# Expert-weight splitting in the MoE loop moved from whole units to half units, with four half-size slots for the rounded part

A Trainium2 kernel in raw Bass, reviewed for correctness before it was run.

## The reference

~~~python
import math
import jax, jax.numpy as jnp
from jax import lax
import numpy as np
D_MODEL = 2048
BATCH = 1
SEQ = 256
DEPTH = 1
DEC_BATCH = 1
DEC_SEQ = 32
PAST_LEN = 128
CHUNK = 64
N_META = 16
D_RNN = 2560
N_RNN_BLOCKS = 16
RNN_BLOCK = D_RNN // N_RNN_BLOCKS
CONV_W = 4
LRU_C = 8.0
N_HEADS_M = 8
DV_M = D_MODEL // N_HEADS_M
DQK_M = DV_M // 2
HQK = N_HEADS_M * DQK_M
HV = N_HEADS_M * DV_M
N_GROUPS = 4
EXPERTS_PER_GROUP = 4
N_EXPERTS = N_GROUPS * EXPERTS_PER_GROUP
TOP_K_IN_GROUP = 2
D_EXPERT = 512
IN_SIZES = (D_RNN, D_RNN, HQK, HQK, HV, HV, 2 * N_HEADS_M, D_MODEL, D_MODEL)
N_IN = 2 * D_RNN + 2 * HQK + 2 * HV + 2 * N_HEADS_M + 2 * D_MODEL
EPS = 1e-6
kernel_name = "hawk_mlstm_hmoe_streaming_step"
F32 = jnp.float32
def rmsnorm(x, w):
    xf = x.astype(F32)
    xf = xf * lax.rsqrt(jnp.mean(xf * xf, axis=-1, keepdims=True) + EPS)
    return (xf * w.astype(F32)).astype(x.dtype)
def rglru_branch(xr, gr, conv_buf, h0, conv_w, conv_b, a_w, a_b, x_w, x_b, lam):
    B, L, _ = xr.shape
    xp = jnp.concatenate([conv_buf.astype(xr.dtype), xr], axis=1)
    xc = conv_b.astype(xr.dtype) + conv_w[0] * xp[:, 0:L]
    for j in range(1, CONV_W):
        xc = xc + conv_w[j] * xp[:, j:j + L]
    new_buf = xp[:, L:]
    xb = xc.reshape(B, L, N_RNN_BLOCKS, RNN_BLOCK)
    r = jax.nn.sigmoid((jnp.einsum('blnc,ncd->blnd', xb, a_w).reshape(B, L, D_RNN) + a_b).astype(F32))
    i = jax.nn.sigmoid((jnp.einsum('blnc,ncd->blnd', xb, x_w).reshape(B, L, D_RNN) + x_b).astype(F32))
    log_a = -LRU_C * r * jax.nn.softplus(-lam.astype(F32))
    a = jnp.exp(log_a)
    u = jnp.sqrt(-jnp.expm1(2.0 * log_a)) * (i * xc.astype(F32))
    u = u.at[:, 0].add(a[:, 0] * h0.astype(F32))
    def combine(left, right):
        a1, b1 = left
        a2, b2 = right
        return a1 * a2, a2 * b1 + b2
    _, h = lax.associative_scan(combine, (a, u), axis=1)
    y = jax.nn.gelu(gr.astype(F32)) * h
    return y.astype(xr.dtype), new_buf, h[:, -1]
def mlstm_block(q, k, v, li, lf, C0, n0, m0):
    L = q.shape[1]
    b = jnp.cumsum(lf.astype(F32), axis=1).transpose(0, 2, 1)
    ig = li.astype(F32).transpose(0, 2, 1)
    m0 = m0.astype(F32)
    C0 = C0.astype(F32)
    n0 = n0.astype(F32)
    qf, kf, vf = q.astype(F32), k.astype(F32), v.astype(F32)
    causal = jnp.tril(jnp.ones((L, L), dtype=bool))
    log_w = jnp.where(causal, b[..., :, None] - b[..., None, :] + ig[..., None, :], -jnp.inf)
    log_inter = b + m0[..., None]
    m = jnp.maximum(log_inter, jnp.max(log_w, axis=-1))
    w_intra = jnp.exp(log_w - m[..., None])
    w_inter = jnp.exp(log_inter - m)
    s = jnp.einsum('bthk,bshk->bhts', qf, kf) * w_intra
    num = jnp.einsum('bhts,bshv->bthv', s, vf) + jnp.einsum('bht,bthk,bhkv->bthv', w_inter, qf, C0)
    den = jnp.sum(s, axis=-1) + w_inter * jnp.einsum('bthk,bhk->bht', qf, n0)
    denom = jnp.maximum(jnp.abs(den), jnp.exp(-m))
    h = num / denom.transpose(0, 2, 1)[..., None]
    m_end = m[..., -1]
    w_end = jnp.exp(b[..., -1:] - b + ig - m_end[..., None])
    decay = jnp.exp(b[..., -1] + m0 - m_end)
    C_new = decay[..., None, None] * C0 + jnp.einsum('bhs,bshk,bshv->bhkv', w_end, kf, vf)
    n_new = decay[..., None] * n0 + jnp.einsum('bhs,bshk->bhk', w_end, kf)
    return h, (C_new, n_new, m_end)
def mlstm_sequence(q, k, v, li, lf, C0, n0, m0, n_lead):
    h_lead, st = mlstm_block(q[:, :n_lead], k[:, :n_lead], v[:, :n_lead],
                             li[:, :n_lead], lf[:, :n_lead], C0, n0, m0)
    rest = q.shape[1] - n_lead
    if rest == 0:
        return h_lead, st
    n_blk = rest // CHUNK
    def to_blocks(a):
        a = a[:, n_lead:]
        a = a.reshape(a.shape[0], n_blk, CHUNK, *a.shape[2:])
        return jnp.moveaxis(a, 1, 0)
    def step(carry, blk):
        h, carry = mlstm_block(*blk, *carry)
        return carry, h
    blocks = (to_blocks(q), to_blocks(k), to_blocks(v), to_blocks(li), to_blocks(lf))
    st, hs = lax.scan(step, st, blocks)
    hs = jnp.moveaxis(hs, 0, 1).reshape(q.shape[0], rest, *hs.shape[3:])
    return jnp.concatenate([h_lead, hs], axis=1), st
def hier_moe(x, w_rg, b_rg, w_re, b_re, w_g, w_u, w_d):
    B, L, D = x.shape
    xf = x.reshape(B * L, D)
    g_logits = (xf @ w_rg + b_rg).astype(F32)
    g_prob = jax.nn.softmax(g_logits, axis=-1)
    g_idx = jnp.argmax(g_logits, axis=-1)
    g_w = jnp.max(g_prob, axis=-1, keepdims=True)
    e_logits = (xf @ w_re + b_re).astype(F32).reshape(-1, N_GROUPS, EXPERTS_PER_GROUP)
    e_in = jnp.einsum('tge,tg->te', e_logits, jax.nn.one_hot(g_idx, N_GROUPS, dtype=F32))
    top_v, top_i = lax.top_k(e_in, TOP_K_IN_GROUP)
    top_w = jax.nn.softmax(top_v, axis=-1) * g_w
    eid = g_idx[:, None] * EXPERTS_PER_GROUP + top_i
    gates = jnp.sum(jax.nn.one_hot(eid, N_EXPERTS, dtype=F32) * top_w[..., None], axis=1)
    out = jnp.zeros((B * L, D), F32)
    for e in range(N_EXPERTS):
        hdn = jax.nn.silu(xf @ w_g[e]) * (xf @ w_u[e])
        out = out + gates[:, e:e + 1] * (hdn @ w_d[e]).astype(F32)
    return out.astype(x.dtype).reshape(B, L, D)
def trunk_layer(x, conv_buf, h0, C0, n0, m0, n_lead, p):
    B, L, _ = x.shape
    xn = rmsnorm(x, p['norm1_w'])
    proj = xn @ p['w_in']
    cuts = []
    acc = 0
    for s in IN_SIZES[:-1]:
        acc += s
        cuts.append(acc)
    xr, gr, q, k, v, og, gif, mg_r, mg_m = jnp.split(proj, cuts, axis=-1)
    y_r, conv_new, h_new = rglru_branch(xr, gr, conv_buf, h0, p['conv_w'], p['conv_b'],
                                        p['rg_a_w'], p['rg_a_b'], p['rg_x_w'], p['rg_x_b'], p['rg_lambda'])
    q = q.reshape(B, L, N_HEADS_M, DQK_M)
    k = k.reshape(B, L, N_HEADS_M, DQK_M) * (DQK_M ** -0.5)
    v = v.reshape(B, L, N_HEADS_M, DV_M)
    gif = gif.astype(F32) + p['b_gates'].astype(F32)
    li = gif[..., :N_HEADS_M]
    lf = jax.nn.log_sigmoid(gif[..., N_HEADS_M:])
    hm, (C_new, n_new, m_new) = mlstm_sequence(q, k, v, li, lf, C0, n0, m0, n_lead)
    hm = hm * lax.rsqrt(jnp.mean(hm * hm, axis=-1, keepdims=True) + EPS)
    hm = hm * p['mlstm_norm_w'].astype(F32).reshape(N_HEADS_M, DV_M)
    y_m = (hm.reshape(B, L, HV) * jax.nn.sigmoid(og.astype(F32))).astype(x.dtype)
    mix = jax.nn.sigmoid(mg_r) * (y_r @ p['w_proj_rnn']) + jax.nn.sigmoid(mg_m) * (y_m @ p['w_proj_mlstm'])
    x = x + mix @ p['w_out']
    x = x + hier_moe(rmsnorm(x, p['norm2_w']), p['w_router_group'], p['b_router_group'],
                     p['w_router_expert'], p['b_router_expert'],
                     p['w_exp_gate'], p['w_exp_up'], p['w_exp_down'])
    dt = x.dtype
    return x, (conv_new.astype(dt), h_new.astype(dt), C_new.astype(dt), n_new.astype(dt), m_new.astype(dt))
def setup_inputs(seed: int = 0) -> dict:
    key = jax.random.key(seed)
    ks = jax.random.split(key, 40)
    def nrm(k, shape, s):
        return s * jax.random.normal(k, shape, F32)
    u = jax.random.uniform(ks[20], (DEPTH, D_RNN), F32, 0.9, 0.999)
    a0 = u ** (1.0 / LRU_C)
    rg_lambda = jnp.log(a0) - jnp.log1p(-a0)
    b_i = nrm(ks[21], (DEPTH, N_HEADS_M), 0.1)
    b_f = jnp.linspace(3.0, 6.0, N_HEADS_M, dtype=F32)[None] + nrm(ks[22], (DEPTH, N_HEADS_M), 0.1)
    return {
        "x_prompt": nrm(ks[0], (BATCH, SEQ, D_MODEL), 1.0),
        "x_sample": nrm(ks[1], (DEC_BATCH, DEC_SEQ, D_MODEL), 1.0),
        "state_rglru_conv": nrm(ks[2], (DEPTH, DEC_BATCH, CONV_W - 1, D_RNN), 1.0),
        "state_rglru_h": nrm(ks[3], (DEPTH, DEC_BATCH, D_RNN), 0.5),
        "state_mlstm_C": nrm(ks[4], (DEPTH, DEC_BATCH, N_HEADS_M, DQK_M, DV_M), 0.05),
        "state_mlstm_n": nrm(ks[5], (DEPTH, DEC_BATCH, N_HEADS_M, DQK_M), 0.05),
        "state_mlstm_m": nrm(ks[6], (DEPTH, DEC_BATCH, N_HEADS_M), 0.5),
        "meta_tokens": nrm(ks[7], (N_META, D_MODEL), 1.0),
        "norm1_w": 1.0 + nrm(ks[8], (DEPTH, D_MODEL), 0.02),
        "w_in": nrm(ks[9], (DEPTH, D_MODEL, N_IN), D_MODEL ** -0.5),
        "b_gates": jnp.concatenate([b_i, b_f], axis=-1),
        "conv_w": nrm(ks[10], (DEPTH, CONV_W, D_RNN), 0.5),
        "conv_b": nrm(ks[11], (DEPTH, D_RNN), 0.01),
        "rg_a_w": nrm(ks[12], (DEPTH, N_RNN_BLOCKS, RNN_BLOCK, RNN_BLOCK), RNN_BLOCK ** -0.5),
        "rg_a_b": nrm(ks[13], (DEPTH, D_RNN), 0.01),
        "rg_x_w": nrm(ks[14], (DEPTH, N_RNN_BLOCKS, RNN_BLOCK, RNN_BLOCK), RNN_BLOCK ** -0.5),
        "rg_x_b": nrm(ks[15], (DEPTH, D_RNN), 0.01),
        "rg_lambda": rg_lambda,
        "mlstm_norm_w": 1.0 + nrm(ks[16], (DEPTH, HV), 0.02),
        "w_proj_rnn": nrm(ks[17], (DEPTH, D_RNN, D_MODEL), D_RNN ** -0.5),
        "w_proj_mlstm": nrm(ks[18], (DEPTH, HV, D_MODEL), HV ** -0.5),
        "w_out": nrm(ks[19], (DEPTH, D_MODEL, D_MODEL), D_MODEL ** -0.5),
        "norm2_w": 1.0 + nrm(ks[23], (DEPTH, D_MODEL), 0.02),
        "w_router_group": nrm(ks[24], (DEPTH, D_MODEL, N_GROUPS), D_MODEL ** -0.5),
        "b_router_group": nrm(ks[25], (DEPTH, N_GROUPS), 0.01),
        "w_router_expert": nrm(ks[26], (DEPTH, D_MODEL, N_EXPERTS), D_MODEL ** -0.5),
        "b_router_expert": nrm(ks[27], (DEPTH, N_EXPERTS), 0.01),
        "w_exp_gate": nrm(ks[28], (DEPTH, N_EXPERTS, D_MODEL, D_EXPERT), D_MODEL ** -0.5),
        "w_exp_up": nrm(ks[29], (DEPTH, N_EXPERTS, D_MODEL, D_EXPERT), D_MODEL ** -0.5),
        "w_exp_down": nrm(ks[30], (DEPTH, N_EXPERTS, D_EXPERT, D_MODEL), D_EXPERT ** -0.5),
        "norm_f_w": 1.0 + nrm(ks[31], (D_MODEL,), 0.02),
    }
def reference(x_prompt, x_sample, state_rglru_conv, state_rglru_h, state_mlstm_C, state_mlstm_n,
              state_mlstm_m, meta_tokens, norm1_w, w_in, b_gates, conv_w, conv_b, rg_a_w, rg_a_b,
              rg_x_w, rg_x_b, rg_lambda, mlstm_norm_w, w_proj_rnn, w_proj_mlstm, w_out, norm2_w,
              w_router_group, b_router_group, w_router_expert, b_router_expert, w_exp_gate,
              w_exp_up, w_exp_down, norm_f_w):
    B = x_prompt.shape[0]
    dt = x_prompt.dtype
    xp = jnp.concatenate([jnp.broadcast_to(meta_tokens.astype(dt)[None], (B, N_META, D_MODEL)), x_prompt], axis=1)
    xs = x_sample
    n_lead_sample = x_sample.shape[1]
    p_conv, p_h, p_C, p_n, p_m = [], [], [], [], []
    s_conv, s_h, s_C, s_n, s_m = [], [], [], [], []
    for l in range(DEPTH):
        p = dict(norm1_w=norm1_w[l], w_in=w_in[l], b_gates=b_gates[l], conv_w=conv_w[l], conv_b=conv_b[l],
                 rg_a_w=rg_a_w[l], rg_a_b=rg_a_b[l], rg_x_w=rg_x_w[l], rg_x_b=rg_x_b[l],
                 rg_lambda=rg_lambda[l], mlstm_norm_w=mlstm_norm_w[l], w_proj_rnn=w_proj_rnn[l],
                 w_proj_mlstm=w_proj_mlstm[l], w_out=w_out[l], norm2_w=norm2_w[l],
                 w_router_group=w_router_group[l], b_router_group=b_router_group[l],
                 w_router_expert=w_router_expert[l], b_router_expert=b_router_expert[l],
                 w_exp_gate=w_exp_gate[l], w_exp_up=w_exp_up[l], w_exp_down=w_exp_down[l])
        xp, st_p = trunk_layer(xp,
                               jnp.zeros((B, CONV_W - 1, D_RNN), dt),
                               jnp.zeros((B, D_RNN), F32),
                               jnp.zeros((B, N_HEADS_M, DQK_M, DV_M), F32),
                               jnp.zeros((B, N_HEADS_M, DQK_M), F32),
                               jnp.zeros((B, N_HEADS_M), F32),
                               N_META, p)
        xs, st_s = trunk_layer(xs, state_rglru_conv[l], state_rglru_h[l], state_mlstm_C[l],
                               state_mlstm_n[l], state_mlstm_m[l], n_lead_sample, p)
        p_conv.append(st_p[0]); p_h.append(st_p[1]); p_C.append(st_p[2]); p_n.append(st_p[3]); p_m.append(st_p[4])
        s_conv.append(st_s[0]); s_h.append(st_s[1]); s_C.append(st_s[2]); s_n.append(st_s[3]); s_m.append(st_s[4])
    y_prompt = rmsnorm(xp, norm_f_w)[:, N_META:]
    y_sample = rmsnorm(xs, norm_f_w)
    return (y_prompt, y_sample,
            jnp.stack(p_conv), jnp.stack(p_h), jnp.stack(p_C), jnp.stack(p_n), jnp.stack(p_m),
            jnp.stack(s_conv), jnp.stack(s_h), jnp.stack(s_C), jnp.stack(s_n), jnp.stack(s_m))
_drawn_inputs = setup_inputs
def setup_inputs(seed=0):
    import zlib
    import numpy as np
    out = dict(_drawn_inputs(seed))
    spreads = {}
    factors = {'rg_a_b': 23.537,
     'rg_x_b': 8.0,
     'mlstm_norm_w': 4.169,
     'b_router_group': 4.352,
     'b_router_expert': 17.966,
     'norm_f_w': 8.28,
     'norm2_w': 3.421}
    for name, (base, spread) in spreads.items():
        noise = np.random.default_rng([zlib.crc32(name.encode()), seed]).standard_normal(out[name].shape)
        drawn = base * np.exp(spread * noise) if base else spread * noise
        out[name] = __import__('jax').numpy.asarray(drawn.astype(out[name].dtype))
    for name, factor in factors.items():
        out[name] = (out[name] * factor).astype(out[name].dtype)
    return out
~~~

## The kernel before

This version passed the check below.

Parts that the change does not touch are left out, as marked.

~~~python
def build(nc, A, O):
    import concourse.bass as bass
    from concourse import mybir
    from contextlib import ExitStack
    F32, I32, U32, F32R = mybir.dt.float32, mybir.dt.int32, mybir.dt.uint32, mybir.dt.float32r
    ACT, ALU, AX = mybir.ActivationFunctionType, mybir.AluOpType, mybir.AxisListType
    P = 128
    NM, DM = A["meta_tokens"].shape
    NP, NS = A["x_prompt"].shape[1], A["x_sample"].shape[1]
    TP = NM + NP
    T = TP + NS
    DR = A["conv_w"].shape[2]
    CW = A["conv_w"].shape[1]
    NB, RB = A["rg_a_w"].shape[1], A["rg_a_w"].shape[2]
    NH, DQK, DV = A["state_mlstm_C"].shape[2:]
    NG, NE = A["w_router_group"].shape[2], A["w_router_expert"].shape[2]
    EG = NE // NG
    DE = A["w_exp_gate"].shape[3]
    EPS = 1e-6
    KD = DM // P
    KR = DR // P
    KE = DE // P
    TT = [(0, P), (P, P), (2 * P, T - 2 * P)]
    NL = TT[2][1]
    PL = TP - 2 * P
    G = 4
    GT = KR // G
    BG = NB // G
    PADDED = T + 2 * (CW - 1)
    CONV = PADDED - (CW - 1)
    S0 = TP + CW - 1
    SEED = 4
    NEG = -1e30
    C_Q = 2 * DR
    C_V = C_Q + 2 * NH * DQK
    C_OG = C_V + NH * DV
    C_GIF = C_OG + NH * DV
    C_MG = C_GIF + 2 * NH
    CAP = P // 2
    NPAIR = NE // 2
    MAXR = -(-T // CAP)
    ROUND_ROWS = NE * CAP
    SLOTS = MAXR * ROUND_ROWS
# ... lines 44 to 50 left out
    xn2_rows = nc.dram_tensor("xn2_rows", (T, DM), F32)
    slot_token = nc.dram_tensor("slot_token", (SLOTS + P, 1), I32)
    slot_out = nc.dram_tensor("slot_out", (SLOTS, DM), F32)
    ctx = ExitStack()
    with ctx:
        place = {}
        def sb(name, shape, dt=F32):
            place[name] = (nc.sbuf_base + 31) // 32 * 32
            return ctx.enter_context(nc.sbuf_tensor(name, shape, dt))
        def rounded(name, host, at, words):
            return nc.alloc_sbuf_tensor_at(name, [P, words], F32R, offset=place[host] + 4 * at)[:, :]
        def sem(name):
            return ctx.enter_context(nc.semaphore(name))
        def bcast(row):
            return row.partition_broadcast(P)
        UW = KD * 2 * P
        ring = sb("ring", [P, 4, UW])
        XNT = sb("XNT", [P, KD, T])
        OG = sb("OG", [P, KD, T])
        BW = 2 * T + 3 * DV
        HB = sb("HB", [P, NH, BW])
        XG = sb("XG", [P, 2 * KR, PADDED])
# ... lines 73 to 78 left out
        CL = sb("CL", [P, KR])
        wgif = sb("wgif", [P, KD, 2 * NH])
        wrt = sb("wrt", [P, KD, NG + NE])
        AB = sb("AB", [P, GT, CONV])
        ST = sb("ST", [P, 2, CW * KR])
# ... lines 84 to 87 left out
        gates8 = sb("gates8", [NH, 12])
        XGf = XG[:, :, :].rearrange("p a b -> p (a b)")
        HBf = HB[:, :, :].rearrange("p a b -> p (a b)")
        OGf = OG[:, :, :].rearrange("p a b -> p (a b)")
        HALF = 3 * DM
        xtok = XGf[:, 0:HALF].rearrange("p (a b) -> p a b", a=3)
        xntok = XGf[:, HALF:2 * HALF].rearrange("p (a b) -> p a b", a=3)
        vstage = HBf[:, 0:3 * P].rearrange("p (a b) -> p a b", a=3)
        junk = HBf[:, 512:512 + DM]
        HV0 = 2 * T
        bd = [[HB[:, i, HV0 + m * 3 * P:HV0 + (m + 1) * 3 * P] for i in range(GT)] for m in range(2)]
        RT = [HB[:, GT + j // 2, HV0 + (j % 2) * 3 * P:HV0 + (j % 2) * 3 * P + CONV] for j in range(GT)]
        tmp = HB[:, NH - 1, HV0 + 3 * P:HV0 + 3 * P + CONV]
        at = [0]
        def ml(n):
            at[0] += n
            assert at[0] <= KR * PADDED
            return XGf[:, at[0] - n:at[0]]
        negM, expnm = ml(T), ml(T)
        rows0 = at[0]
        kh, qh, vh = ml(T), ml(T), ml(3 * DV)
        DW = T + TP - P - NS + NL
        dw, hh, sq = ml(DW), ml(2 * T), ml(2 * T)
        rd, es, kp, ks = ml(T), ml(T), ml(3 * DQK), ml(DQK)
        c0, cn = ml(DV), ml(2 * DV)
# ... lines 113 to 120 left out
        gidx = sb("gidx", [P, 1], I32)
        RTW = sb("RTW", [P, 6])
        bank = [ctx.enter_context(nc.psum_tensor(f"bank{i}", [P, 512], F32)) for i in range(8)]
        V_N1, V_N2, V_MN, V_CB = 0, KD, 2 * KD, 3 * KD
        V_AB, V_XB, V_LM = V_CB + KR, V_CB + 2 * KR, V_CB + 3 * KR
        V_CW, V_H0, V_CS = P, P + CW * KR, 2 * P
        SC = [(P, 0, TP, 0), (P, TP, TP - P, P), (NL, TP + TP - P, NL, 2 * P)]
        slot_full = [sem(f"slot_full{b}") for b in range(4)]
        groups_done, dve_evac, act_evac = sem("groups_done"), sem("dve_evac"), sem("act_evac")
        dve_steps, act_steps = sem("dve_steps"), sem("act_steps")
        n0b = sq[:, 0:P]
        diag8 = sb("diag8", [NH, 2 * NH])[:, :]
        zeros_i = sb("zeros_i", [P, (SLOTS + P) // P], I32)
        junk2 = HBf[:, 8000:8000 + DM]
        xn2t = HBf[:, KD // 4 * BW:KD // 4 * BW + KD * T].rearrange("p (k t) -> p k t", k=KD)
        rows = HBf[:, 0:DM]
        xs = rounded("xs", "HB", DM, 2 * DM).rearrange("p (k e c) -> p k e c", k=KD, e=2)
        ysb = HBf[:, 3 * DM:5 * DM].rearrange("p (e n) -> p e n", e=2)
        w_raw = [ring[:, b, :] for b in range(4)]
        w_low = [rounded(f"w_low{b}", "ring", b * UW, UW) for b in range(4)]
        XKf = XGf[:, HALF:2 * HALF]
        w_high = [rounded("w_high0", "XNT", 0, UW), rounded("w_high1", "XG", HALF, UW)]
        HC = KE * CAP
        gu = XKf[:, UW:UW + 2 * DE].rearrange("p (a n) -> p a n", a=2)
        sg = XKf[:, UW + 2 * DE:UW + 2 * DE + HC]
        hf = XKf[:, UW + 2 * DE + HC:UW + 2 * DE + 2 * HC]
        hs_high = rounded("hs_high", "XG", HALF + UW + 2 * DE + 2 * HC, HC)
        hs_low = rounded("hs_low", "XG", HALF + UW + 2 * DE + 3 * HC, HC)
        add2 = tri[:, 0:CAP]
        y1 = xntok
        y2 = HBf[:, 0:HALF].rearrange("p (a b) -> p a b", a=3)
        nb2, nbf = OGf[:, 0:DM], OGf[:, DM:2 * DM]
        rt_at = [2 * DM]
        def rt(n, a=3):
            rt_at[0] += a * n
            assert rt_at[0] <= KD * T
            return OGf[:, rt_at[0] - a * n:rt_at[0]].rearrange("p (a n) -> p a n", a=a)
        brt = rt(NG + NE, 1)[:, 0, :]
        gl, el = rt(NG), rt(NE)
        gmx, gkey, goh = rt(1), rt(NG), rt(NG)
# ... lines 161 to 167 left out
        PIECES = []
# ... lines 169 to 174 left out
        TOUCH = {(i, j) for (b_, _, _, i, _) in PIECES for j in range(GT)
                 if j * P < RB * (b_ + 1) and (j + 1) * P > RB * b_}
        BDP = len(PIECES)
        GATE_SEED = GT + 1
        VA_ROWS, VB_ROWS, VC_ROWS = 3 * KD + 4 * KR, CW * KR + KR, (CW - 1) * KR
        NVEC, NPAR = 10, 6
        G_QK = 2 * KR
        G_V = G_QK + 8 * G
        G_MG = G_V + 3 * NH
        G_PR = G_MG + 2 * KD
        G_PM = G_PR + KD
        G_OUT = G_PM + KD
        G_MOE = G_OUT + KD
        TURNS = 2 * KR // 8 + G + 2 + 4 + KD // 4 + 2 * (KD // 8)
        LOADS_MOE = [TURNS] * 4
# ... lines 190 to 219 left out
        head_done = sem("head_done")
        st_t = sem("st_t")
        x2_ready = sem("x2_ready")
        x2_t = sem("x2_t")
        xn2_ready = sem("xn2_ready")
        xn2t_ready = sem("xn2t_ready")
        xn2_t = sem("xn2_t")
        st_ready = sem("st_ready")
        logits = sem("logits")
        chosen = sem("chosen")
        rank_mm = sem("rank_mm")
        rows_gathered = sem("rows_gathered")
        rows_t_done = sem("rows_t_done")
        xgt_ready = sem("xgt_ready")
        h_act = sem("h_act")
        w_split = sem("w_split")
        add2_ready = sem("add2_ready")
        w_rest = sem("w_rest")
        gu_copied = sem("gu_copied")
        gu_summed = sem("gu_summed")
        xs_high = sem("xs_high")
        h_steps = sem("h_steps")
        y_out = sem("y_out")
        y_free = sem("y_free")
        x_loaded = sem("x_loaded")
        ss_init = sem("ss_init")
        ss_done = sem("ss_done")
        var_ready = sem("var_ready")
        std_ready = sem("std_ready")
        lam_abs = sem("lam_abs")
        lam_exp = sem("lam_exp")
        gelu_done = sem("gelu_done")
        gated = sem("gated")
        a_ready = sem("a_ready")
        sq_ready = sem("sq_ready")
        sqrt_done = sem("sqrt_done")
        z_abs = sem("z_abs")
# ... lines 257 to 314 left out
        def _(sp):
            freed = [None] * 4
            def stream(iters, groups, start, unit):
                def load(i, b):
                    dst, src = unit(i, b)
                    sp.dma_start(dst, src).then_inc(slot_full[b], 16)
                for b in range(4):
                    if freed[b] is not None:
                        sp.wait_ge(groups_done, freed[b])
                    load(0, b)
                if iters > 1:
                    with sp.Fori(0, iters - 1) as i:
                        for b in range(4):
                            sp.wait_ge(groups_done, i * (4 * groups) + start + (b + 1) * groups)
                            load(i + 1, b)
                for b in range(4):
# ... lines 331 to 355 left out
            for b in range(4):
                sp.wait_ge(groups_done, freed[b])
                sp.dma_start(unit_view(b, b), expert_unit(slice(0, 1), b)).then_inc(slot_full[b], 16)
            sp.wait_ge(rounds_ready, 1)
            n = sp.value_load(nrounds[0:1, 0:1], min_val=1, max_val=MAXR)
            with sp.Fori(0, n) as r:
                with sp.Fori(0, NPAIR) as q:
                    for u in range(4, 12):
                        sp.wait_ge(groups_done, (r * NPAIR + q) * 12 + (G_MOE + u - 3))
                        sp.dma_start(unit_view(u % 4, u % 6), expert_unit(bass.ds(q * 2 + u // 6, 1), u % 6)
                                     ).then_inc(slot_full[u % 4], 16)
                    nq = (q + 1) % NPAIR
                    for b in range(4):
                        sp.wait_ge(groups_done, (r * NPAIR + q) * 12 + (G_MOE + 8 + b + 1))
                        sp.dma_start(unit_view(b, b), expert_unit(bass.ds(nq * 2, 1), b)).then_inc(slot_full[b], 16)
            for b in range(4):
                wait_apart(sp, rounds_ready, slot_full[b], n * (NPAIR * 3 * 16) + (LOADS_MOE[b] + 1) * 16)
        @block.tensor
        def _(pe):
# ... lines 375 to 390 left out
            def dense(i, turn, jj, evac, seen, rhs, nk=KD, tiles=2):
# ... lines 392 to 397 left out
                for k in range(nk):
                    last = pe.matmul(bank[jj % 4][:, 0:T], w[:, k, c:c + P], rhs(k), start=(k == 0), stop=(k == nk - 1))
                last.then_inc(groups_done, 1)
            def xnt(k):
                return XNT[:, k, :]
# ... lines 403 to 410 left out
            with pe.Fori(0, G) as g:
                for m in range(2):
# ... lines 413 to 416 left out
                    for j in range(GT):
                        pe.wait_ge(gate_evac, g * (2 * GT) + (SEED + m * GT + (1 if j == 4 else 0)))
                        src = [i for i in (j - 1, j, j + 1) if (i, j) in TOUCH]
                        for i in src:
# ... lines 421 to 434 left out
            with pe.Fori(0, 2) as i:
                for b in range(4):
                    pe.wait_ge(slot_full[b], (i + (turn + 1)) * 16)
                    for c, (t, n) in enumerate(TT):
                        jj = b * 3 + c
                        pe.wait_ge(dve_evac, i * 12 + (dve_seen + jj + SEED - 3))
                        for k in range(KD):
                            last = pe.matmul(bank[jj % 4][0:n, 0:2 * P], XNT[:, k, t:t + n],
                                             ring[:, b, k * 2 * P:(k + 1) * 2 * P], start=(k == 0), stop=(k == KD - 1))
                        last.then_inc(groups_done, 1)
            turn += 2
            dve_seen += 24
# ... lines 447 to 529 left out
            for i, (t, n) in enumerate(TT):
                for q in range(KD // 4):
# ... lines 532 to 534 left out
                    for k in range(4 * q, 4 * q + 4):
                        last = pe.transpose(bank[u % 4][0:n, (k % 4) * P:(k % 4 + 1) * P], XNT[:, k, t:t + n], ident[:, :])
                    last.then_inc(x2_t, 1)
            pe.wait_ge(x2_ready, 3 * KD // 4)
# ... lines 539 to 545 left out
            pe.wait_ge(xn2t_ready, KD)
            pe.wait_ge(st_ready, 1)
            R = NG + NE
            for i, (t, n) in enumerate(TT):
                for k in range(KD):
                    last = pe.matmul(bank[4][0:n, i * R:(i + 1) * R], xn2t[:, k, t:t + n], wrt[:, k, :],
                                     start=(k == 0), stop=(k == KD - 1))
            last.then_inc(logits, 1)
            pe.wait_ge(chosen, 1)
            for i, (t, n) in enumerate(TT):
                for j in range(i + 1):
                    m = TT[j][1]
                    pe.matmul(bank[5][0:n, i * NE:(i + 1) * NE], (before if j == i else ones)[0:m, 0:n],
                              picked[0:m, j, :], start=(j == 0), stop=(j == i))
            for j, (_, m) in enumerate(TT):
                last = pe.matmul(bank[6][:, 0:NE], ones[0:m, :], picked[0:m, j, :], start=(j == 0), stop=(j == 2))
            last.then_inc(rank_mm, 1)
            pe.wait_ge(add2_ready, 1)
            pe.wait_ge(rounds_ready, 1)
            nr = pe.value_load(nrounds[0:1, 0:1], min_val=1, max_val=MAXR)
            def gather_transpose(p1):
                pe.wait_ge(rows_gathered, p1 * 16)
                for b in range(4):
                    for c in range(4):
                        k = 4 * b + c
                        last = pe.transpose(bank[b][:, c * P:(c + 1) * P], rows[:, k * P:(k + 1) * P], ident[:, :])
                last.then_inc(rows_t_done, 1)
            gather_transpose(1)
            with pe.Fori(0, nr * NPAIR) as p:
                for e in range(2):
                    if e == 0:
                        pe.wait_ge(xgt_ready, p + 1)
                    for u in range(4):
                        ru, c = 6 * e + u, u // 2
                        pe.wait_ge(w_rest, p * 12 + (ru + 1))
                        if u % 2 == 0:
                            pe.wait_ge(gu_copied, p * 4 + (2 * e + c + 1))
                        for k in range(KD // 2):
                            lhs = xs[:, (u % 2) * (KD // 2) + k, e, :]
                            for part in (w_high[ru % 2], w_low[ru % 4]):
                                last = pe.matmul(bank[4 + c][:, 0:DE], lhs, part[:, k * DE:(k + 1) * DE],
                                                 start=(u % 2 == 0 and k == 0 and part is w_high[ru % 2]),
                                                 stop=(u % 2 == 1 and k == KD // 2 - 1 and part is not w_high[ru % 2]))
                        last.then_inc(groups_done, 1)
                    if e == 1:
                        pe.wait_ge(y_out, p * 2 + 2)
                        gather_transpose(p + 2)
                    pe.wait_ge(h_act, p * 2 + (e + 1))
                    for c in range(2):
                        pe.wait_ge(gu_copied, p * 4 + (2 * e + c + 3))
                        for j in range(KE):
                            last = pe.matmul(bank[6][:, (c * KE + j) * CAP:(c * KE + j + 1) * CAP],
                                             gu[:, c, j * P:(j + 1) * P], add2[:, :], start=True, stop=True)
                    last.then_inc(gu_summed, 1)
                    pe.wait_ge(h_act, p * 2 + (e + 2))
                    if e == 0:
                        pe.wait_ge(y_out, p * 2 + 1)
                    else:
                        pe.wait_ge(xgt_ready, p + 2)
                    for u in range(2):
                        ru = 6 * e + 4 + u
                        pe.wait_ge(w_rest, p * 12 + (ru + 1))
                        for c in range(2):
                            for k in range(KE):
                                cols = slice(k * (DM // 2) + c * DE, k * (DM // 2) + (c + 1) * DE)
                                hh, hl = hs_high[:, k * CAP:(k + 1) * CAP], hs_low[:, k * CAP:(k + 1) * CAP]
                                dst = bank[2 * u + c][0:CAP, 0:DE]
                                pe.matmul(dst, hh, w_high[ru % 2][:, cols], start=(k == 0), stop=False)
                                pe.matmul(dst, hl, w_high[ru % 2][:, cols], start=False, stop=False)
                                last = pe.matmul(dst, hh, w_low[ru % 4][:, cols], start=False, stop=(k == KE - 1))
                        last.then_inc(groups_done, 1)
        @block.scalar
        def _(act):
            own = Steps(act, act_steps)
            def load_x(done):
                split = [(0, NM, P - NM), (P - NM, 0, P), (2 * P - NM, 0, PL)]
                act.dma_start(xtok[0:NM, 0, :], A["meta_tokens"]).then_inc(done, 16)
                for i, (r, p0, n) in enumerate(split):
                    act.dma_start(xtok[p0:p0 + n, i, :], A["x_prompt"][0, r:r + n, :]).then_inc(done, 16)
                act.dma_start(xtok[PL:NL, 2, :], A["x_sample"][0]).then_inc(done, 16)
            load_x(x_loaded)
            def rows_of(name, k):
                return A[name].rearrange("a (k f) -> (a k) f", k=k)
            r = 0
            for name, k in (("norm1_w", KD), ("norm2_w", KD), ("mlstm_norm_w", KD), ("conv_b", KR),
                            ("rg_a_b", KR), ("rg_x_b", KR), ("rg_lambda", KR)):
                act.dma_start(vstage[r:r + k, 0, :], rows_of(name, k)).then_inc(vec_loaded, 16)
                r += k
# ... lines 634 to 650 left out
            act.activation(tmp[:, 0:KR], tmp[:, 0:KR], ACT.Exp, scale=-1.0).then_inc(lam_exp, 1)
            act.sem_inc(act_evac, SEED)
            act.sem_inc(gate_evac, SEED)
            act.wait_ge(dve_evac, SEED + 2 * KR)
            act.activation(XG[:, KR:2 * KR, :], XG[:, KR:2 * KR, :], ACT.Gelu_apprx_tanh).then_inc(gelu_done, 1)
            def group(g, first, dest):
                for m in range(2):
                    for jj in range(4 * m, 4 * m + 4):
                        act.wait_ge(groups_done, g * 8 + (G_QK + first * 8 + jj + 1))
                        act.activation(dest(g, jj), bank[jj % 4][:, 0:T], ACT.Copy).then_inc(act_evac, 1)
                    if m == 0:
                        act.wait_ge(group_done, g + (first + 1))
                    for j in range(GT):
                        act.wait_ge(gate_mm, g * (2 * GT) + (GATE_SEED + first * 2 * GT + m * GT + j + 1))
                        b0 = (V_AB, V_XB)[m] + first * GT + j
                        act.activation(RT[j] if m == 0 else AB[:, j, :], bank[4 + j % 4][:, 0:CONV], ACT.Sigmoid,
                                       bias=vec[:, bass.ds(g * GT + b0, 1)]).then_inc(gate_evac, 1)
                act.wait_ge(gated, g + (first + 1))
# ... lines 669 to 698 left out
            with act.Fori(0, NH // 2) as hp:
                for e in range(2):
                    h = hp * 2 + e
                    h1 = hp * 2 + (e + 1)
                    def merge_tile(j):
                        wait_apart(act, gt_ready, groups_done, hp * 8 + (G_MG + 4 * e + j + 1))
                        act.activation(HB[:, bass.ds(h, 1), j * T:(j + 1) * T].rearrange("p a t -> p (a t)"),
                                       bank[j][:, 0:T], ACT.Copy).then_inc(act_evac, 1)
                    act.wait_ge(pe_kt, h1)
                    act.activation(kh, HB[:, bass.ds(h, 1), T:2 * T].rearrange("p a t -> p (a t)"), ACT.Copy,
# ... lines 709 to 712 left out
                    act.wait_ge(pe_scores, hp * 2 + (e + 2))
                    act.activation(es, bank[6][:, 0:T], ACT.Copy).then_inc(es_ready, 1)
                    act.wait_ge(d_ready, h1)
                    act.activation(small2[:, :], bank[5][:, TP:T], ACT.Exp,
# ... lines 717 to 722 left out
                    act.wait_ge(h_ready, h1)
                    act.activation(sq, hh, ACT.Square).then_inc(sq_h, 1)
                    merge_tile(2)
                    act.wait_ge(vr_ready, h1)
# ... lines 727 to 735 left out
            load_x(xr_loaded)
            act.wait_ge(groups_done, G_OUT)
            act.dma_start(nb2, bcast(A["norm2_w"][0])).then_inc(nb_loaded, 16)
            act.dma_start(nbf, bcast(A["norm_f_w"])).then_inc(nb_loaded, 16)
            act.dma_start(brt[:, 0:NG], bcast(A["b_router_group"][0])).then_inc(nb_loaded, 16)
            act.dma_start(brt[:, NG:NG + NE], bcast(A["b_router_expert"][0])).then_inc(nb_loaded, 16)
            act.wait_ge(x2_ready, 3 * KD // 4)
            act.wait_ge(groups_done, G_MOE)
            for i, (t, n) in enumerate(TT):
                act.activation(junk2[0:n], xtok[0:n, i, :], ACT.Square, accum_out=small[0:n, 9 + i:10 + i]).then_inc(ss2_done, 1)
                act.wait_ge(ss2_done, i + 1)
            act.wait_ge(var2, 1)
            act.activation(small[:, 12:15], small[:, 12:15], ACT.Sqrt).then_inc(std2, 1)
            act.wait_ge(cols_e, 1)
            act.activation(gkey, gkey, ACT.Exp)
            act.activation(ex, ex, ACT.Exp).then_inc(exps_e, 1)
            act.sem_inc(gu_copied, 2)
            act.wait_ge(rounds_ready, 1)
            act.wait_ge(xn2_stored, 16 * 3)
            nr = act.value_load(nrounds[0:1, 0:1], min_val=1, max_val=MAXR)
            def split_weights(p, ru):
                b = ru % 4
                act.wait_ge(slot_full[b], (p * 3 + (ru // 4 + LOADS_MOE[b] + 1)) * 16)
                act.wait_ge(groups_done, p * 12 + (G_MOE + ru - 1))
                act.activation(w_high[ru % 2], w_raw[b], ACT.Copy).then_inc(w_split, 1)
            def split_rows(p1):
                act.wait_ge(rows_t_done, p1)
                for b in range(4):
                    act.activation(xs[:, 4 * b:4 * b + 4, :, 0:CAP],
                                   bank[b][:, :].rearrange("p (k e c) -> p k e c", k=4, e=2), ACT.Copy).then_inc(xs_high, 1)
            def copy_gu(p, e, c):
                act.wait_ge(groups_done, p * 12 + (G_MOE + 6 * e + 2 * c + 2))
                if c == 0:
                    act.wait_ge(gu_summed, p * 2 + (e + 1))
                act.activation(gu[:, c, :], bank[4 + c][:, 0:DE], ACT.Copy).then_inc(gu_copied, 1)
            act.sem_inc(gu_summed, 1)
            split_rows(1)
            split_weights(0, 0)
            with act.Fori(0, nr * NPAIR) as p:
                for e in range(2):
                    for u in range(1, 4):
                        split_weights(p, 6 * e + u)
                    copy_gu(p, e, 0)
# ... lines 779 to 793 left out
        def _(v):
# ... lines 795 to 806 left out
            def root_mean(a, b, n_, ready, rooted):
                v.tensor_scalar(small[:, b:b + 3], small[:, a:a + 3], 1.0 / n_, EPS, ALU.mult, ALU.add).then_inc(ready, 1)
                v.wait_ge(rooted, 1)
            v.sem_inc(cn_ready, 1)
            v.memset(small[:, :], 1.0).then_inc(ss_init, 1)
            v.wait_ge(vec_transposed, 1)
# ... lines 813 to 823 left out
            for k in range(KD):
                v.wait_ge(x_transposed, k + 1)
                v.tensor_scalar(XNT[:, k, :], bank[k % 4][:, 0:T], vec[:, V_N1 + k:V_N1 + k + 1], None, ALU.mult).then_inc(xnt_ready, 1)
            v.wait_ge(lam_exp, 1)
            log1p(tmp[:, 0:KR], tmp[:, KR:2 * KR], tmp[:, 2 * KR:3 * KR], CL[:, :])
# ... lines 829 to 836 left out
            with v.Fori(0, 2 * KR // 8) as i:
                for jj in range(8):
                    v.wait_ge(groups_done, i * 8 + (jj + 1))
                    dst = XG[:, bass.ds(i * 8 + jj, 1), :].rearrange("p a t -> p (a t)")
                    v.tensor_copy(dst[:, CW - 1:CW - 1 + TP], bank[jj % 4][:, 0:TP])
                    v.tensor_copy(dst[:, S0 + CW - 1:PADDED], bank[jj % 4][:, TP:T]).then_inc(dve_evac, 1)
            v.wait_ge(dve_evac, SEED + 2 * KR)
            for c, first in ((0, TP), (1, PADDED - (CW - 1))):
# ... lines 845 to 862 left out
            with v.Fori(0, G) as g:
                own.enter(g, 6 * GT + 1)
                XC = XG[:, bass.ds(g * GT, GT), :]
                YR = XG[:, bass.ds(g * GT + KR, GT), :]
# ... lines 867 to 912 left out
            with v.Fori(0, 2) as i:
                for b in range(4):
                    for c, (t, n) in enumerate(TT):
                        jj = 3 * b + c
                        v.wait_ge(groups_done, i * 12 + (G_V + jj + 1))
                        dst = HB[0:n, bass.ds(i * 4 + b, 1), HV0 + c * DV:HV0 + (c + 1) * DV].rearrange("p a t -> p (a t)")
                        v.tensor_copy(dst, bank[jj % 4][0:n, 0:DV]).then_inc(dve_evac, 1)
            v.wait_ge(gt_mm, 1)
            for i, (t, n) in enumerate(TT):
# ... lines 922 to 926 left out
            with v.Fori(0, NH) as h:
# ... lines 928 to 957 left out
                v.tensor_tensor(hh[:, 0:T], bank[6][:, 0:T], rd, ALU.mult)
                v.tensor_tensor(hh[:, T:2 * T], bank[7][:, 0:T], rd, ALU.mult).then_inc(h_ready, 1)
                v.wait_ge(pe_kt, h + 2)
                for i, (t, n) in enumerate(TT):
# ... lines 962 to 974 left out
                og = OG[:, bass.ds(h * 2, 2), :].rearrange("p a t -> p (a t)")
                v.tensor_tensor(og, og, hh, ALU.mult).then_inc(head_done, 1)
                v.wait_ge(pe_cn, h + 2)
                v.tensor_copy(cn[:, 0:DV], bank[6][:, 0:DV])
# ... lines 979 to 984 left out
            with v.Fori(0, KD // 4) as i:
                v.wait_ge(mg_ready, i + 1)
                for j in range(4):
                    v.wait_ge(groups_done, i * 4 + (G_PR + j + 1))
                    m = HB[:, bass.ds(i, 1), j * T:(j + 1) * T].rearrange("p a t -> p (a t)")
                    v.tensor_tensor(m, m, bank[j][:, 0:T], ALU.mult).then_inc(dve_evac, 1)
            v.wait_ge(dve_evac, SEED + 2 * KR + 24 + KD)
            with v.Fori(0, KD // 8) as i:
                own.enter(i, 8)
                for jj in range(8):
                    b, j = jj // 4, jj % 4
                    v.wait_ge(mg_ready, i * 2 + (KD // 4 + b + 1))
                    v.wait_ge(groups_done, i * 8 + (G_PM + jj + 1))
                    m = HB[:, bass.ds(i * 2 + (KD // 4 + b), 1), j * T:(j + 1) * T].rearrange("p a t -> p (a t)")
                    r_ = HB[:, bass.ds(i * 2 + b, 1), j * T:(j + 1) * T].rearrange("p a t -> p (a t)")
# ... lines 1000 to 1002 left out
            with v.Fori(0, KD // 8) as i:
                for jj in range(8):
                    v.wait_ge(groups_done, i * 8 + (G_OUT + jj + 1))
                    v.tensor_copy(XNT[:, bass.ds(i * 8 + jj, 1), :].rearrange("p a t -> p (a t)"),
                                  bank[jj % 4][:, 0:T]).then_inc(dve_evac, 1)
# ... lines 1008 to 1032 left out
            R = NG + NE
# ... lines 1034 to 1046 left out
            first_max(gl, gkey, gmx, goh)
            step(v.tensor_tensor(gkey, gl, wide_(gmx, NG), ALU.subtract))
            pg = prod.rearrange("p a (g j) -> p (a g) j", g=NG)
            step(v.tensor_tensor(pg, el.rearrange("p a (g j) -> p (a g) j", g=NG),
# ... lines 1051 to 1054 left out
            first_max(e2, ekey, v2, o2)
            v.tensor_tensor(ex, v2, v1, ALU.subtract).then_inc(cols_e, 1)
            for E_, o_ in ((E1, o1), (E2, o2)):
                for i in range(3):
# ... lines 1059 to 1074 left out
            for m in range(1, MAXR):
                step(v.tensor_scalar(slt, rk, float(m * CAP), float(ROUND_ROWS - CAP), ALU.is_ge, ALU.mult))
                step(v.tensor_tensor(sl, sl, slt, ALU.add))
            for c, E_ in enumerate((E1, E2)):
                step(v.tensor_tensor(slt, E_, sl, ALU.mult))
                step(v.tensor_reduce(slf[:, :, c:c + 1], slt, AX.X, ALU.add))
            step(v.tensor_copy(slot_i[:, :, :], slf.rearrange("p a c -> p c a")))
            step(v.tensor_reduce(cmx[:, 0:1], bank[6][:, 0:NE], AX.X, ALU.max))
            step(v.memset(cmx[:, 1:2], 1.0))
            for m in range(1, MAXR):
                step(v.scalar_tensor_tensor(out=cmx[:, 1:2], in0=cmx[:, 0:1], scalar=float(m * CAP), in1=cmx[:, 1:2],
                                            op0=ALU.is_gt, op1=ALU.add))
            v.tensor_copy(nrounds[:, :], cmx[:, 1:2]).then_inc(rounds_ready, 1)
            v.sem_inc(h_act, 1)
            v.sem_inc(y_out, 1)
            v.wait_ge(rounds_ready, 1)
            nr = v.value_load(nrounds[0:1, 0:1], min_val=1, max_val=MAXR)
            def rest_of_weights(p, ru):
                v.wait_ge(w_split, p * 12 + (ru + 1))
                v.tensor_tensor(w_low[ru % 4], w_raw[ru % 4], w_high[ru % 2].bitcast(F32), ALU.subtract).then_inc(w_rest, 1)
            def rest_of_rows(p):
                for b in range(4):
                    v.wait_ge(xs_high, p * 4 + (b + 1))
                    last = v.tensor_tensor(xs[:, 4 * b:4 * b + 4, :, CAP:2 * CAP],
                                           bank[b][:, :].rearrange("p (k e c) -> p k e c", k=4, e=2),
                                           xs[:, 4 * b:4 * b + 4, :, 0:CAP].bitcast(F32), ALU.subtract)
                last.then_inc(xgt_ready, 1)
            for b in range(4):
                v.wait_ge(xs_high, b + 1)
                last = v.tensor_tensor(xs[:, 4 * b:4 * b + 4, :, CAP:2 * CAP],
                                       bank[b][:, :].rearrange("p (k e c) -> p k e c", k=4, e=2),
                                       xs[:, 4 * b:4 * b + 4, :, 0:CAP].bitcast(F32), ALU.subtract)
            last.then_inc(xgt_ready, 1)
            v.wait_ge(w_split, 1)
            v.tensor_tensor(w_low[0], w_raw[0], w_high[0].bitcast(F32), ALU.subtract).then_inc(w_rest, 1)
            with v.Fori(0, nr * NPAIR) as p:
                for e in range(2):
                    for u in range(1, 5):
                        rest_of_weights(p, 6 * e + u)
                    v.wait_ge(silu_done, p * 2 + (e + 1))
                    v.tensor_tensor(hf, sg, bank[6][:, HC:2 * HC], ALU.mult).then_inc(h_steps, 1)
                    v.wait_ge(h_steps, p * 4 + (2 * e + 1))
                    v.tensor_copy(hs_high, hf).then_inc(h_steps, 1)
                    v.wait_ge(h_steps, p * 4 + (2 * e + 2))
                    v.tensor_tensor(hs_low, hf, hs_high.bitcast(F32), ALU.subtract).then_inc(h_act, 1)
                    if e == 1:
                        rest_of_rows(p + 1)
                    rest_of_weights(p, 6 * e + 5)
                    rest_of_weights(p, 6 * e + 6)
                    v.wait_ge(groups_done, p * 12 + (G_MOE + 6 * e + 6))
                    if e == 0:
                        v.wait_ge(y_free, p + 1)
                    for b in range(4):
                        last = v.tensor_copy(ysb[0:CAP, e, b * DE:(b + 1) * DE], bank[b][0:CAP, 0:DE])
                    last.then_inc(y_out, 1)
            v.wait_ge(y_loaded, 16 * 6)
# ... lines 1131 to 1137 left out
            v.wait_ge(fin_sq, 3)
            root_mean(18, 21, DM, fin_var, fin_std)
            step(v.reciprocal(small[:, 0:3], small[:, 21:24]))
            for i, (t, n) in enumerate(TT):
# ... lines 1142 to 1144 left out
        def _(pool):
# ... lines 1146 to 1149 left out
            for e in range(NE):
                pool.memset(kc[:, e:e + 1], float(e * CAP))
            for j in range(EG):
                pool.memset(kc[:, NE + j:NE + j + 1], float(EG - j))
# ... lines 1154 to 1203 left out
            pool.wait_ge(rounds_ready, 1)
            pool.tensor_tensor(add2[:, :], ident[:, 0:CAP], ident[:, CAP:P], ALU.add).then_inc(add2_ready, 1)
            for c in range(2):
                for i, (t, n) in enumerate(TT):
# ... lines 1208 to 1212 left out
            with pool.If(nr > 1):
                step(pool.memset(HBf[:, 2 * DM:3 * DM], 0.0))
                with pool.Fori(0, (SLOTS - ROUND_ROWS) // P) as k:
                    pool.dma_start(slot_out[bass.ds(k * P + ROUND_ROWS, P), :], HBf[:, 2 * DM:3 * DM]).then_inc(rest_zeroed, 16)
                pool.wait_ge(rest_zeroed, (SLOTS - ROUND_ROWS) // P * 16)
            with pool.Else():
# ... lines 1219 to 1226 left out
            with pool.Fori(0, nr * NPAIR) as p:
# ... lines 1228 to 1230 left out
                pool.wait_ge(y_out, p * 2 + 3)
                pool.dma_start(slot_out[bass.ds(p * P, P), :].rearrange("(e s) n -> s e n", e=2), ysb[0:CAP]).then_inc(y_stored, 16)
                pool.wait_ge(y_stored, (p + 1) * 16)
                pool.sem_inc(y_free, 1)
            wait_apart(pool, rounds_ready, y_stored, nr * (NPAIR * 16))
            wait_apart(pool, rounds_ready, rows_gathered, nr * (NPAIR * 16) + 16)
            wait_apart(pool, rounds_ready, xgt_ready, nr * NPAIR + 1)
            wait_apart(pool, rounds_ready, groups_done, nr * (NPAIR * 12) + G_MOE)
            def results(table):
                for c, dst in enumerate((y1, y2)):
# ... lines 1241 to 1253 left out
def kernel(**inputs):
# ... lines 1255 to 1260 left out
    for name, value in inputs.items():
        a = np.ascontiguousarray(value)
        arrays["in_" + name] = a
        A[name] = nc.dram_tensor("in_" + name, a.shape, mybir.dt.from_np(a.dtype), kind="ExternalInput").ap()
# ... lines 1265 to 1270 left out
    for key, shape in shapes.items():
        O[key] = nc.dram_tensor("out_" + key, tuple(shape), mybir.dt.float32, kind="ExternalOutput").ap()
# ... lines 1273 to 1276 left out
~~~

## The change

The MoE loop splits each streamed weight unit into a rounded high part and a remainder, so that float32r matmuls keep float32 accuracy. The change does the split, the subtraction and the matmuls per half unit. The two full-size `w_high` buffers become four half-size slots in the same memory, and a new semaphore `halves_used` releases the first half early. ScalarE, VectorE and TensorE can then overlap within a unit, with unchanged arithmetic.

~~~diff
--- before.py
+++ after.py
@@ -135,12 +135,18 @@
         xn2t = HBf[:, KD // 4 * BW:KD // 4 * BW + KD * T].rearrange("p (k t) -> p k t", k=KD)
         rows = HBf[:, 0:DM]
         xs = rounded("xs", "HB", DM, 2 * DM).rearrange("p (k e c) -> p k e c", k=KD, e=2)
         ysb = HBf[:, 3 * DM:5 * DM].rearrange("p (e n) -> p e n", e=2)
+        def half(slot, ru, c):
+            if ru % 6 < 4:
+                return slot[:, c * HW:(c + 1) * HW].rearrange("p (k n) -> p k n", k=KE)
+            return slot.rearrange("p (k n) -> p k n", k=KE)[:, :, c * DE:(c + 1) * DE]
+        HW = UW // 2
         w_raw = [ring[:, b, :] for b in range(4)]
         w_low = [rounded(f"w_low{b}", "ring", b * UW, UW) for b in range(4)]
         XKf = XGf[:, HALF:2 * HALF]
-        w_high = [rounded("w_high0", "XNT", 0, UW), rounded("w_high1", "XG", HALF, UW)]
+        w_high = [rounded(f"w_high{c}", "XNT" if c < 2 else "XG", (0 if c < 2 else HALF) + c % 2 * HW, HW)
+                  .rearrange("p (k n) -> p k n", k=KE) for c in range(4)]
         HC = KE * CAP
         gu = XKf[:, UW:UW + 2 * DE].rearrange("p (a n) -> p a n", a=2)
         sg = XKf[:, UW + 2 * DE:UW + 2 * DE + HC]
         hf = XKf[:, UW + 2 * DE + HC:UW + 2 * DE + 2 * HC]
@@ -234,8 +240,9 @@
         h_act = sem("h_act")
         w_split = sem("w_split")
         add2_ready = sem("add2_ready")
         w_rest = sem("w_rest")
+        halves_used = sem("halves_used")
         gu_copied = sem("gu_copied")
         gu_summed = sem("gu_summed")
         xs_high = sem("xs_high")
         h_steps = sem("h_steps")
@@ -560,8 +567,9 @@
             for j, (_, m) in enumerate(TT):
                 last = pe.matmul(bank[6][:, 0:NE], ones[0:m, :], picked[0:m, j, :], start=(j == 0), stop=(j == 2))
             last.then_inc(rank_mm, 1)
             pe.wait_ge(add2_ready, 1)
+            pe.sem_inc(halves_used, 2)
             pe.wait_ge(rounds_ready, 1)
             nr = pe.value_load(nrounds[0:1, 0:1], min_val=1, max_val=MAXR)
             def gather_transpose(p1):
                 pe.wait_ge(rows_gathered, p1 * 16)
@@ -576,17 +584,20 @@
                     if e == 0:
                         pe.wait_ge(xgt_ready, p + 1)
                     for u in range(4):
                         ru, c = 6 * e + u, u // 2
-                        pe.wait_ge(w_rest, p * 12 + (ru + 1))
                         if u % 2 == 0:
                             pe.wait_ge(gu_copied, p * 4 + (2 * e + c + 1))
-                        for k in range(KD // 2):
-                            lhs = xs[:, (u % 2) * (KD // 2) + k, e, :]
-                            for part in (w_high[ru % 2], w_low[ru % 4]):
-                                last = pe.matmul(bank[4 + c][:, 0:DE], lhs, part[:, k * DE:(k + 1) * DE],
-                                                 start=(u % 2 == 0 and k == 0 and part is w_high[ru % 2]),
-                                                 stop=(u % 2 == 1 and k == KD // 2 - 1 and part is not w_high[ru % 2]))
+                        for f in range(2):
+                            pe.wait_ge(w_rest, p * 24 + (2 * ru + f + 1))
+                            high, low = w_high[(2 * ru + f) % 4], half(w_low[ru % 4], ru, f)
+                            for k in range(KE):
+                                kk = ((u % 2) * 2 + f) * KE + k
+                                lhs = xs[:, kk, e, :]
+                                pe.matmul(bank[4 + c][:, 0:DE], lhs, high[:, k, :], start=(kk == 0), stop=False)
+                                last = pe.matmul(bank[4 + c][:, 0:DE], lhs, low[:, k, :], start=False, stop=(kk == KD - 1))
+                            if f == 0:
+                                last.then_inc(halves_used, 1)
                         last.then_inc(groups_done, 1)
                     if e == 1:
                         pe.wait_ge(y_out, p * 2 + 2)
                         gather_transpose(p + 2)
@@ -603,17 +614,19 @@
                     else:
                         pe.wait_ge(xgt_ready, p + 2)
                     for u in range(2):
                         ru = 6 * e + 4 + u
-                        pe.wait_ge(w_rest, p * 12 + (ru + 1))
                         for c in range(2):
+                            pe.wait_ge(w_rest, p * 24 + (2 * ru + c + 1))
+                            high, low = w_high[(2 * ru + c) % 4], half(w_low[ru % 4], ru, c)
+                            dst = bank[2 * u + c][0:CAP, 0:DE]
                             for k in range(KE):
-                                cols = slice(k * (DM // 2) + c * DE, k * (DM // 2) + (c + 1) * DE)
                                 hh, hl = hs_high[:, k * CAP:(k + 1) * CAP], hs_low[:, k * CAP:(k + 1) * CAP]
-                                dst = bank[2 * u + c][0:CAP, 0:DE]
-                                pe.matmul(dst, hh, w_high[ru % 2][:, cols], start=(k == 0), stop=False)
-                                pe.matmul(dst, hl, w_high[ru % 2][:, cols], start=False, stop=False)
-                                last = pe.matmul(dst, hh, w_low[ru % 4][:, cols], start=False, stop=(k == KE - 1))
+                                pe.matmul(dst, hh, high[:, k, :], start=(k == 0), stop=False)
+                                pe.matmul(dst, hl, high[:, k, :], start=False, stop=False)
+                                last = pe.matmul(dst, hh, low[:, k, :], start=False, stop=(k == KE - 1))
+                            if c == 0:
+                                last.then_inc(halves_used, 1)
                         last.then_inc(groups_done, 1)
         @block.scalar
         def _(act):
             own = Steps(act, act_steps)
@@ -755,10 +768,14 @@
             nr = act.value_load(nrounds[0:1, 0:1], min_val=1, max_val=MAXR)
             def split_weights(p, ru):
                 b = ru % 4
                 act.wait_ge(slot_full[b], (p * 3 + (ru // 4 + LOADS_MOE[b] + 1)) * 16)
-                act.wait_ge(groups_done, p * 12 + (G_MOE + ru - 1))
-                act.activation(w_high[ru % 2], w_raw[b], ACT.Copy).then_inc(w_split, 1)
+                for c in range(2):
+                    if c == 0:
+                        act.wait_ge(halves_used, p * 12 + (ru + 1))
+                    else:
+                        act.wait_ge(groups_done, p * 12 + (G_MOE + ru - 1))
+                    act.activation(w_high[(2 * ru + c) % 4], half(w_raw[b], ru, c), ACT.Copy).then_inc(w_split, 1)
             def split_rows(p1):
                 act.wait_ge(rows_t_done, p1)
                 for b in range(4):
                     act.activation(xs[:, 4 * b:4 * b + 4, :, 0:CAP],
@@ -1089,10 +1106,12 @@
             v.sem_inc(y_out, 1)
             v.wait_ge(rounds_ready, 1)
             nr = v.value_load(nrounds[0:1, 0:1], min_val=1, max_val=MAXR)
             def rest_of_weights(p, ru):
-                v.wait_ge(w_split, p * 12 + (ru + 1))
-                v.tensor_tensor(w_low[ru % 4], w_raw[ru % 4], w_high[ru % 2].bitcast(F32), ALU.subtract).then_inc(w_rest, 1)
+                for c in range(2):
+                    v.wait_ge(w_split, p * 24 + (2 * ru + c + 1))
+                    v.tensor_tensor(half(w_low[ru % 4], ru, c), half(w_raw[ru % 4], ru, c),
+                                    w_high[(2 * ru + c) % 4].bitcast(F32), ALU.subtract).then_inc(w_rest, 1)
             def rest_of_rows(p):
                 for b in range(4):
                     v.wait_ge(xs_high, p * 4 + (b + 1))
                     last = v.tensor_tensor(xs[:, 4 * b:4 * b + 4, :, CAP:2 * CAP],
@@ -1104,10 +1123,9 @@
                 last = v.tensor_tensor(xs[:, 4 * b:4 * b + 4, :, CAP:2 * CAP],
                                        bank[b][:, :].rearrange("p (k e c) -> p k e c", k=4, e=2),
                                        xs[:, 4 * b:4 * b + 4, :, 0:CAP].bitcast(F32), ALU.subtract)
             last.then_inc(xgt_ready, 1)
-            v.wait_ge(w_split, 1)
-            v.tensor_tensor(w_low[0], w_raw[0], w_high[0].bitcast(F32), ALU.subtract).then_inc(w_rest, 1)
+            rest_of_weights(0, 0)
             with v.Fori(0, nr * NPAIR) as p:
                 for e in range(2):
                     for u in range(1, 5):
                         rest_of_weights(p, 6 * e + u)
~~~

## The check

The check is the build for the chip, then a run in the instruction-level simulator with its race detector on. The run must end, and the outputs must be finite and agree with the reference within bounds. The ways it can end:

A. it passes
B. a data race: two accesses to the same memory (SBUF, PSUM or DRAM) that nothing orders, a PSUM bank conflict among them
C. a semaphore race: a wait that different increments can meet, or an increment or clear that is not ordered with a wait and can change what the wait sees
D. deadlock or hang: instructions wait on each other for ever, whether the build finds the cycle, the simulator stops, or the run times out
E. NaN or inf turns up in an output or on the way
F. wrong values: finite, but they differ from the reference by more than the check allows
G. a read of memory that was never written or still holds another tile's data, or an access out of bounds
H. the build refuses the kernel: no space, an operand or instruction that the hardware rules do not allow, or a check of the builder such as low-precision accumulation
I. the chip stops the program with an error

## The review, before the run

**Shapes and layout.** UW = 16·256 = 4096, so HW = 2048, with KE = 4 and DE = 512.
- A gate/up unit holds 8 k-blocks of 512 words. `slot[:, c * HW:(c + 1) * HW]` takes four whole blocks.
- A down unit holds 4 rows of 1024 words. `[:, :, c * DE:(c + 1) * DE]` selects the same columns as the old `k * (DM // 2) + c * DE`.
- `ru % 6 < 4` is also right for ru = 6..9 and for the prefetched ru = 12.
- The four `w_high` slots cover XNT words 0..4095 and XG words HALF..HALF+4095, exactly the old two buffers.

**`w_high` reuse.** Half h = 2·ru + c uses slot h % 4. There are 24 halves per trip, a multiple of 4, so the mapping holds across trips. Half (n, c), with n = 12p + ru, replaces half (n−2, c).
- For c = 0, `halves_used` stands at 2 + (n−1) = n+1 once unit n−2's first half is consumed. ScalarE waits for `p * 12 + (ru + 1)` = n+1, which is exact.
- For c = 1, `groups_done` ≥ G_MOE + n − 1 means unit n−2 is complete.
- Units 0 and 1 are let through by `pe.sem_inc(halves_used, 2)`. The older contents of XNT and XG stay guarded by ScalarE's earlier waits on G_MOE and `rows_t_done`, as before.
- VectorE's read of the old half is ordered too: the matmul that increments had waited for `w_rest`.

**`w_split` and `w_rest`.** Each now rises 24 per trip, from one producer each. The waits are `p * 24 + (2 * ru + c + 1)`. The prologue `rest_of_weights(0, 0)` supplies 1 and 2, and ru = 12 supplies the next trip's first two. After the last trip the prefetched unit needs `halves_used` ≥ N+1, while 2+N is reached, so nothing hangs.

**In-place remainder in `ring`.** `w_low` lies over `w_raw`. VectorE writes half 0 after ScalarE has finished reading half 0. ScalarE may then be reading half 1, and later TensorE reads low half 0 while VectorE writes low half 1. For gate/up the ranges are contiguous and disjoint.

For down units they interleave: words 0..511, 1024..1535 and so on against 512..1023, 1536..2047 and so on. No byte is shared, but a check by bounding range would see 0..3583 against 512..4095. This place deserves the least trust, although a byte-accurate detector has nothing to report.

**Refilling a slot.** SP waits on `groups_done` for the whole unit. That increment sits on the second half's last matmul, after both `w_rest` waits, so both engines have finished with the slot. `last` is rebound between the two increments, so no matmul carries both.

**PSUM.** kk = ((u % 2)·2 + f)·4 + k runs from 0 to 15 across the two units. `start` falls only on the first high matmul and `stop` only on the last low one. The PSUM page of the Trainium skill says a start clears the written bits of the whole bank in the quadrants it touches; here there is one group per bank, so none is cut. Bank 4+c is still guarded by `gu_copied`, and banks 0..3 by `y_out` and `xgt_ready`. Waiting for `gu_copied` before `w_rest` changes nothing, since both come before the first matmul.

**Deadlock.** Every new wait is the old one or weaker, and each engine keeps its order of units. Any schedule of the old version is still possible.

**Semaphore order.** `halves_used` is raised only by TensorE, with the seed before the loop. Each wait from 3 upward is met by one particular matmul; waits 1 and 2 are met by the seed.

**End of loop.** The final gather into `y1` overlaps `w_high[2]` and `w_high[3]`. Pool waits for all `groups_done`, and the extra split of ru = 12 touches only XNT and ring slot 0.

**Numerics and build.** Products, their order and the float32r dtypes are unchanged. Rearranged, sliced and bitcast operands of this kind are already used for `xs`. No SBUF is added, and one semaphore is new.

Chances: A 0.84, B 0.06, C 0.02, D 0.02, E 0.01, F 0.02, G 0.01, H 0.02, I 0.00.

Forecast: A

## The result

The version passed the check.

## Which parts matter

Each of these was run through the same check:

- the change without its part at lines 580 to 615 (from `pe.wait_ge(w_rest, p * 12 + (ru + 1))`) of the kernel before: was refused by the build ("IndexError: slice (Some(0), Some(512), None) for dimension 1 is out of range [0, 4] for [128, 4, 512] /   line 1286, in kernel: build(nc, A, O) /   line 380, in build: @block.tensor")
- the change without its part at lines 759 to 760 (from `act.wait_ge(groups_done, p * 12 + (G_MOE + ru - 1))`) of the kernel before: was refused by the build ("AssertionError: activation free size mismatch: AP[0] has 2048 elements per partition, AP[1] has 4096 elements per partition /   line 1287, in kernel: build(nc, A, O) /   line 630, in build: @block.scalar")
- the change without its part at lines 1093 to 1109 (from `v.wait_ge(w_split, p * 12 + (ru + 1))`) of the kernel before: was refused by the build ("AssertionError: tensor_tensor free size mismatch: AP[0] has 4096 elements per partition, AP[2] has 2048 elements per partition /   line 1290, in kernel: build(nc, A, O) /   line 810, in build: @block.vector")

## Why

**What the runs decide.** The full change passed: the run ended, with no race reported and values within bounds. All three versions with a part left out were refused by the build over shapes. The old TensorE slice met `[128, 4, 512]`, the old ScalarE copy set 2048 elements against 4096, and the old VectorE subtraction set 4096 against 2048. They show that the three engines must change together. None reached the simulator, so none tests the new ordering, and the rest here is read from the code.

**Reuse of a high half.** Let n = 12p + ru, and let c be the half. ScalarE writes slot (2n + c) % 4, last used by unit n−2 for the same c; 24 halves a trip keep this mapping over trips.

For c = 0, `pe.sem_inc(halves_used, 2)` and one increment per unit give n+1 when TensorE has used the first half of unit n−2. That is what `act.wait_ge(halves_used, p * 12 + (ru + 1))` asks. For c = 1, `act.wait_ge(groups_done, p * 12 + (G_MOE + ru - 1))` means that unit n−2 is complete.

VectorE also reads the old high half. TensorE takes `w_rest` for that half before the matmul that releases it, so the release covers both readers.

Small slips here, not run:
- With a seed of 3, ScalarE could overwrite the first half of unit n−2 while only unit n−3 is known to be used, which is a race.
- With a seed of 0, the program hangs. In code order TensorE stands at `pe.wait_ge(w_rest, ...)` for unit 0, before the matmul that raises `halves_used`. ScalarE stands at the `halves_used` wait in `split_weights(0, 0)`, before its copy, and VectorE stands at the `w_split` wait in `rest_of_weights(0, 0)`. ScalarE waits for TensorE, TensorE for VectorE, and VectorE for ScalarE.

**In-place remainder.** `w_low` lies on the same bytes as `w_raw`. VectorE waits per half for `w_split`, so ScalarE has finished reading that half. ScalarE may still be reading the other half, which is safe because `half` gives both engines the same disjoint words: two runs of 2048 for gate and up, alternating runs of 512 for down. Had ScalarE or VectorE alone kept contiguous halves for down units, VectorE could have overwritten raw words that ScalarE had still to read (not run).

**Layout.** `ru % 6 < 4` also serves ru = 6 to 9 and the prefetched ru = 12. With `ru < 4`, the gate and up units of the second expert would yield block 2k + f where the matmul's `kk` expects block 4f + k. Weights would meet the wrong blocks of `xs`, which gives wrong values; the prefetched ru = 12 would also be split in the down layout while TensorE reads it as ru = 0 in the other (not run).

**Counts.** `w_split` and `w_rest` rise by 24 a trip. `rest_of_weights(0, 0)` takes the first two, and ru = 12 takes the first two of the next trip. After N units the prefetch needs `halves_used` at N+1, and 2+N is reached.

**Slot refill and PSUM.** SP still waits on `groups_done`, raised on the last matmul of the second half, so neither half of the slot is in use. `start=(kk == 0)` and `stop=(kk == KD - 1)` each fall once per pair of units, on the same products in the same order as before.

**What stays open.** No run removes only the seed, an increment or one wait, so no run shows that each is necessary. Whether the checked inputs made `nr` exceed 1 is not shown either; the counts hold for any number of trips. No timing is printed, so the gain in overlap is not shown.

## On a chip

Whether the halves are faster on a chip is open: ScalarE and VectorE now issue twice as many weight instructions, and the VectorE page of the Trainium skill says that those engines pay a fixed extra cost per SBUF-source instruction, though 2048 elements is above the 512 it advises. Nothing shown tells how closely the chip's float32r rounding follows the simulator's.

## The review in hindsight

The forecast was right. The deciding step was to number the units over all trips and write "Half (n, c), with n = 12p + ru, replaces half (n−2, c)". From this the value n+1 of `halves_used` follows for every trip, with seed and prefetch included. The note that TensorE's release also covers VectorE's read of the old high half closed the second reader.

One step is loose: "Every new wait is the old one or weaker". It does not hold for the first half of unit 0. The old wait was `groups_done` at G_MOE − 1, which ScalarE had already passed. The new one needs the seed, which TensorE gives only after `pe.wait_ge(add2_ready, 1)`.

It does no harm, and the code shows why. ScalarE runs `split_rows(1)` first and waits there for `rows_t_done`, which TensorE raises in `gather_transpose(1)`, after the seed. The claim of no deadlock needed that line.

The place given least trust, the interleaved halves of down units, was fairly chosen and rightly closed by counting words. The race detector reported nothing there.

## What to carry to other kernels

When a buffer's hand-over is cut into smaller pieces, number the pieces over all trips, write down which piece each one replaces, and check that the seed plus increments reach the waited value only when every reader of the replaced piece is done, and that they do reach it for the first pieces and for the prefetch after the last trip. Let every engine take a piece through one helper, as `half` does here, and count its words for each layout, since in an in-place split a word shared by two pieces can be overwritten before it is read. A build that refuses a half-applied change over shapes shows that the shapes of its parts disagree; it says nothing about the order of accesses.
